# A change to a kernel

A Trainium2 kernel in raw Bass. Each change is traced through the code before it is run; then its result is given, and at the end why.

## The inputs

From the reference program:

~~~python
D_MODEL = 1024
BATCH = 1
SEQ = 256
DEPTH = 4
DEC_BATCH = 8
DEC_SEQ = 1
PAST_LEN = 1024
PAGE_SIZE = 128
N_MIXERS = 3
N_A = (DEPTH + 2) // 3
N_B = (DEPTH + 1) // 3
N_C = DEPTH // 3
EPS = 1e-6
F32 = jnp.float32
M_DINNER = 2 * D_MODEL
M_HEADDIM = 64
M_HEADS = M_DINNER // M_HEADDIM
M_GROUPS = 4
M_DSTATE = 128
M_CONV = 4
M_GN = M_GROUPS * M_DSTATE
M_CONV_DIM = M_DINNER + 2 * M_GN
M_PROJ = M_DINNER + M_CONV_DIM + M_HEADS
M_CHUNK = 128
N_HEADS = 16
HEAD_DIM = D_MODEL // N_HEADS
KV_HEADS = 4
HPG = N_HEADS // KV_HEADS
KV_DIM = KV_HEADS * HEAD_DIM
CMP_BLOCK = 32
CMP_STRIDE = 16
SEL_BLOCK = 64
SEL_TOPK = 16
WINDOW = 512
SEL_QBLK = 32
WIN_QBLK = 128
NSA_PROJ = N_HEADS * HEAD_DIM + 6 * KV_DIM + 3 * N_HEADS
SCALE = HEAD_DIM ** -0.5
REL_BUCKETS = 32
REL_MAX_DIST = 128
H_DK = 128
H_HEADS = D_MODEL // H_DK
H_DV = D_MODEL // H_HEADS
H_CHUNK = 32
MOE_GROUPS = 4
MOE_EPG = 4
MOE_EXPERTS = MOE_GROUPS * MOE_EPG
MOE_TOPK = 2
MOE_FF = 512
~~~

The reference program's inputs, by name, type and shape:

~~~text
x_prompt: float32 [1, 256, 1024]
x_sample: float32 [8, 1, 1024]
state_ssm: float32 [2, 8, 32, 64, 128]
state_conv: float32 [2, 8, 3, 3072]
cache_kv_cmp: float32 [1, 80, 128, 2, 4, 64]
cache_kv_sel: float32 [1, 80, 128, 2, 4, 64]
cache_kv_win: float32 [1, 8, 512, 2, 4, 64]
state_hgrn: float32 [1, 8, 8, 128, 128]
page_table: int32 [8, 8]
norm_g: float32 [4, 2, 1024]
rel_table: float32 [32, 16]
m_w_in: float32 [2, 1024, 5152]
m_conv_w: float32 [2, 4, 3072]
m_conv_b: float32 [2, 3072]
m_dt_bias: float32 [2, 32]
m_a_log: float32 [2, 32]
m_d: float32 [2, 32]
m_norm_g: float32 [2, 2048]
m_w_out: float32 [2, 2048, 1024]
n_w_in: float32 [1, 1024, 2608]
n_q_g: float32 [1, 64]
n_k_g: float32 [1, 3, 64]
n_cmp_pe: float32 [1, 2, 32, 64]
n_cmp_w1: float32 [1, 2, 2048, 64]
n_cmp_w2: float32 [1, 2, 64, 64]
n_w_out: float32 [1, 1024, 1024]
h_w_in: float32 [1, 1024, 4096]
h_lb: float32 [4, 1024]
h_norm_g: float32 [1, 128]
h_w_out: float32 [1, 1024, 1024]
moe_w_rg: float32 [4, 1024, 4]
moe_b_rg: float32 [4, 4]
moe_w_re: float32 [4, 1024, 16]
moe_b_re: float32 [4, 16]
moe_w1: float32 [4, 16, 1024, 512]
moe_w3: float32 [4, 16, 1024, 512]
moe_w2: float32 [4, 16, 512, 1024]
~~~

## The kernel

This version passes the check below. Parts that the changes do not touch are left out, as marked.

~~~python
import math
from contextlib import ExitStack, contextmanager
import numpy as np
import concourse.bass as bass
from concourse import mybir
ALU = mybir.AluOpType
ACT = mybir.ActivationFunctionType
AX = mybir.AxisListType
F32 = mybir.dt.float32
I32 = mybir.dt.int32
U32 = mybir.dt.uint32
D = 1024
LP = 256
NB = 8
T = LP + NB
KT = D // 128
# ... lines 17 to 19 left out
CI = DI // 128
NCH = 24
# ... lines 22 to 35 left out
NE = 16
FF = 512
CAP = 64
UNTAKEN = 1000
# ... lines 40 to 53 left out
def constants():
# ... lines 55 to 80 left out
    c["slot_no"] = np.tile(np.arange(2 * CAP) - UNTAKEN * 1.0, (128, 1))
# ... lines 82 to 88 left out
    off, at = {}, 0
# ... lines 90 to 110 left out
class Count:
    def __init__(self, sem, step=1):
        self.sem, self.step, self.n, self.start = sem, step, 0, 0
        self.turn = 0
    def one(self):
        self.n += self.step
        return self.sem, self.step
    def of(self, i, per, k):
        return self.sem, i * (per * self.step) + (self.start + k * self.step)
    def now(self):
        return self.sem, self.turn + self.n
    def at(self, k):
        return self.sem, self.start + k * self.step
# ... lines 124 to 131 left out
class Core:
    def __init__(self, nc, ctx):
        self.nc, self.ctx, self.counts, self.blocks = nc, ctx, {}, 0
        self.owned, self.spare, self.made = {}, {}, 0
        self.bank = [ctx.enter_context(nc.psum_tensor(f"bank{i}", [128, 512], F32)) for i in range(8)]
    def sb(self, name, shape, dt=F32, ctx=None):
        return (ctx or self.ctx).enter_context(self.nc.sbuf_tensor(name, shape, dt))
    def count(self, name, step=1):
        if name not in self.counts:
            self.counts[name] = Count(self.ctx.enter_context(self.nc.semaphore(name)), step)
        return self.counts[name]
    @contextmanager
    def own(self):
        def count(name, step=1, soft=False):
            if name not in self.owned:
                spare = self.spare.setdefault((step, soft), [])
                if spare:
                    c = spare.pop()
                else:
                    c = Count(self.ctx.enter_context(self.nc.semaphore(f"own_{self.made}")), step)
                    self.made += 1
                c.start, c.soft = c.n, soft
                self.owned[name] = c
            return self.owned[name]
        yield count
# ... lines 157 to 162 stand in the diff
            c.start = c.n
        with self.nc.Block(no_gpsimd_drain=True) as b:
# ... lines 165 to 167 left out
        self.core = core
# ... lines 169 to 203 left out
def build(nc, I, O):
    with ExitStack() as ctx:
        core = Core(nc, ctx)
        sb, count, bank = core.sb, core.count, core.bank
# ... lines 208 to 210 left out
        xT = sb("xT", [128, KT, T])
# ... lines 212 to 217 left out
        def cst(name):
            a, n = coff[name]
            return consts[:, a:a + n]
# ... lines 221 to 223 left out
        ident, ones = cst("ident"), cst("ones")
# ... lines 225 to 263 left out
            def link(ins):
                ins.then_inc(*c.one())
                eng.wait_ge(*c.now())
                return ins
# ... lines 268 to 374 left out
def ssd_layer(env, count, j, layer):
    (nc, core, I, O, W, cst, par, xT, uT, eps, scratch, linker, ident, ones, w_dt) = (
        env[k] for k in ("nc", "core", "I", "O", "W", "cst", "par", "xT", "uT", "eps", "scratch", "linker", "ident", "ones", "w_dt"))
    bank = core.bank
# ... lines 379 to 386 left out
    conv_begun, dec_added, conv_silu = count("conv_begun"), count("dec_added"), count("conv_silu")
# ... lines 388 to 420 left out
    with ExitStack() as st:
        def sb(name, shape, dt=F32):
            return core.sb(n + name, shape, dt, st)
# ... lines 424 to 456 left out
        with core.block() as block:
# ... lines 458 to 856 left out
            def _(dve):
# ... lines 858 to 880 left out
                def step(i):
# ... lines 882 to 895 left out
                def weigh(u):
# ... lines 897 to 901 left out
                    for out, r in ((xdt, 0), (xdd, 32)):
                        ins = nc.vector.tensor_tensor(out[:, u % 2].rearrange("p (h d) -> p h d", h=8), src,
# ... lines 904 to 919 left out
                def take_rows(u):
                    g = u // 2
                    dve.wait_ge(*rows_made.at(u + 1))
                    for i in range(4):
                        k = 4 * g + i
                        ins = nc.vector.scalar_tensor_tensor(out=xbc[:, k, chunk(u)], in0=xbc[:, k, chunk(u)], scalar=par("m_d", j * CI + k),
# ... lines 926 to 1007 left out
                for t in range(KT):
# ... lines 1009 to 1011 left out
                    nc.vector.tensor_tensor(xT[:, t], xT[:, t], part[t % 2], ALU.add).then_inc(*out_added.one())
# ... lines 1013 to 1015 left out
def moe(env, layer):
    (nc, core, I, O, W, cst, par, xT, uT, eps, scratch, linker, ident, ones) = (
        env[k] for k in ("nc", "core", "I", "O", "W", "cst", "par", "xT", "uT", "eps", "scratch", "linker", "ident", "ones"))
    count, bank = core.count, core.bank
    pe_done, act_done, dve_done = (count(n) for n in ("pe_done", "act_done", "dve_done"))
    n = f"e{layer}_"
    TT = 3
    tok0 = (T - 128, 0, 128)
    PAIR = 2 * CAP
    PAIRS = NE // 2
    FOUR = 4
    with ExitStack() as st:
        def sb(name, shape, dt=F32):
            return core.sb(n + name, shape, dt, st)
# ... lines 1030 to 1033 left out
        ahead = sb("ahead", [128, TT * 5, 4, 4])
# ... lines 1035 to 1037 left out
        taken = sb("taken", [128, TT + 1, NE])
        row = sb("row", [128, TT * NE])
# ... lines 1040 to 1048 stand in the diff
        halves = tuple((t, h) for t in range(TT) for h in range(2))
        mark = {}
# ... lines 1051 to 1064 left out
        def in_room(at, shape):
            size = math.prod(shape[1:])
            names = "abcd"[:len(shape) - 1]
            flat = room[0:shape[0], at:at + size]
            return flat.rearrange(f"p ({' '.join(names)}) -> p {' '.join(names)}", **dict(zip(names, shape[1:])))
# ... lines 1070 to 1072 left out
        w_row = in_room(0, [128, TT, 2, CAP])
        from_row = in_room(384, [PAIR, T])
        pos, base = sb("pos", [128, 2, NE]), sb("base", [128, TT, NE])
        held = sb("held", [128, 2, NE])
        spot, jump, bound = (sb(name, [128, 2, PAIRS]) for name in ("spot", "jump", "bound"))
        slot, weight = sb("slot", [128, TT, PAIRS]), sb("weight", [128, TT, PAIRS])
        from_prompt, from_last = sb("from_prompt", [128, 2, CAP]), sb("from_last", [128, 2, CAP], I32)
        xg = in_room(648, [128, EK, PAIR])
        sg = in_room(1672, [PAIR, FF])
        hg = in_room(2184, [PAIR, FF])
# ... lines 1083 to 1088 stand in the diff
            _, full, _, parts, fills = place(number(p, key))
            return full.sem, 16 * parts * (fills + 1)
# ... lines 1091 to 1099 left out
        gate_filled, up_filled, turned, down_filled = count("gate_filled"), count("up_filled"), count("turned"), count("down_filled")
        gathered, back_filled, weights_turned = count("gathered"), count("back_filled"), count("weights_turned")
# ... lines 1102 to 1107 stand in the diff
        norms = [{name: count(f"{name}_{way}") for name in ("x_squared", "x_norm_step")} for way in ("gathered", "dense")]
# ... lines 1109 to 1117 stand in the diff
            for c, total in (("x_squared", KT), ("x_norm_step", 4)):
                gathered_total[norms[0][c]] = dense_total[norms[1][c]] = total
        if layer == 3:
            for way, totals in zip(y_sent, (gathered_total, dense_total)):
                totals[way] = 16 * KT
        def store_y(act, sent, ended):
            for c in range(KT):
                act.wait_ge(*ended(c))
                act.dma_start(O["yT"][:, c], xT[:, c]).then_inc(*sent.one())
        def square_x(act, norm, b, ended):
            for c in range(KT):
                act.wait_ge(*ended(c))
                if c == 0:
                    nc.scalar.activation(x_rs[:, 0:1], eps[:, 0:1], ACT.Sqrt)
                nc.scalar.activation(x_sq[:, c], xT[:, c], ACT.Square).then_inc(*norm["x_squared"].one())
            act.wait_ge(*norm["x_norm_step"].at(1))
            nc.scalar.activation(x_rs[:], bank[b][:, 0:env["QT4"]], ACT.Sqrt, bias=eps[:, 0:1], scale=1.0 / D).then_inc(*norm["x_norm_step"].one())
        def sum_x(pe, norm, b):
# ... lines 1136 to 1138 left out
            mm.then_inc(*norm["x_norm_step"].one())
            env["keep_warm"](ones, xT[:, 0], 2)
            pe.wait_ge(*norm["x_norm_step"].at(3))
            env["spread_quarters"](x_rs[:]).then_inc(*norm["x_norm_step"].one())
        def norm_x(dve, norm):
            dve.wait_ge(*norm["x_norm_step"].at(2))
            nc.vector.reciprocal(x_rs[:], x_rs[:]).then_inc(*norm["x_norm_step"].one())
        def only(norm, *names):
            return tuple(norm[name] for name in names) if layer < 3 else ()
        def stored(way):
            return (y_sent[way],) if layer == 3 else ()
        def leave(eng, totals, counts):
            for c in counts:
                eng.sem_inc(c.sem, totals[c])
        with core.block() as block:
# ... lines 1154 to 1164 left out
            def _(dve):
                link = linker(dve, dve_done)
                TTn = nc.vector.tensor_tensor
# ... lines 1168 to 1188 left out
                link(nc.vector.tensor_reduce(top[:], sets, AX.X, ALU.max))
                link(TTn(ex[:].rearrange("p t g e -> p (t g) e"), sets, top[:].rearrange("p (a o) -> p a o", o=1).to_broadcast([128, TT * 5, 4]), ALU.subtract))
# ... lines 1191 to 1193 left out
                                                    in1=bank[0][:, 0:TT * NE], op0=ALU.mult, op1=ALU.add))
                first, second = slice(0, PAIRS), slice(PAIRS, NE)
# ... lines 1196 to 1206 stand in the diff
                        nc.vector.tensor_tensor(mask[:], numbers, bound, ALU.is_ge).then_inc(*to_row_ready.one())
                def save_places():
# ... lines 1209 to 1212 left out
                def free_places(done):
# ... lines 1214 to 1221 left out
                    link(nc.vector.scalar_tensor_tensor(out=bound[:], in0=spot[:], scalar=-float(CAP), in1=bound[:], op0=ALU.add, op1=ALU.is_ge))
                    link(TTn(bound[:], bound[:], held[:, :, second], ALU.mult))
                    link(TTn(spot[:], spot[:], jump[:], ALU.add))
                    link(TTn(spot[:], spot[:], bound[:], ALU.add))
                    link(TTn(jump[:], taken[:, 1:TT, first], taken[:, 1:TT, second], ALU.add))
                    link(nc.vector.scalar_tensor_tensor(out=spot[:], in0=jump[:], scalar=2.0 * UNTAKEN, in1=spot[:], op0=ALU.mult, op1=ALU.add))
# ... lines 1228 to 1233 stand in the diff
                                            places.to_broadcast([128, NE, NB]), ALU.is_equal).then_inc(*first_rows.one())
                def add_decode(h, p):
                    few = xg[:, 4 * h:4 * h + 4].rearrange("p k (e r) -> p k e r", e=2)[:, :, :, 0:NB]
                    decode = x_dec[:, 4 * h:4 * h + 4].rearrange("p k (e q) r -> p k e (q r)", e=2)[:, :, :, bass.ds(p * NB, NB)]
                    nc.vector.tensor_tensor(few, few, decode, ALU.add).then_inc(*xg_ready.one())
                def fill_first(h):
                    nc.vector.tensor_copy(xg[:, 4 * h:4 * h + 4], bank[X[h]][:].rearrange("p (k r) -> p k r", k=4)).then_inc(*xg_copied.one())
                    dve.wait_ge(*xg_copied.now())
                    add_decode(h, 0)
                def fill(p):
                    def spread(mask):
                        return mask[:].rearrange("p (o e) r -> p o (e r)", o=1).to_broadcast([128, 4, PAIR])
                    dve.wait_ge(*to_row_ready.now())
                    for h in range(2):
                        dve.wait_ge(*gathered.of(p, 2, 3 + h))
                        nc.vector.tensor_tensor(xg[:, 4 * h:4 * h + 4], bank[Y[h]][:].rearrange("p (k r) -> p k r", k=4), spread(from_prompt), ALU.mult) \
                            .then_inc(*xg_copied.one())
                    for h in range(2):
                        dve.wait_ge(*xg_copied.now())
                        nc.vector.tensor_copy(v[:, 0, 7:8], v[:, 0, 5:6])
                        nc.vector.copy_predicated(xg[:, 4 * h:4 * h + 4], spread(from_last), bank[X[h]][:].rearrange("p (k r) -> p k r", k=4)) \
                            .then_inc(*xg_copied.one())
# ... lines 1256 to 1262 stand in the diff
                    link = linker(dve, done)
                    dve.wait_ge(*act_done.at(8))
                    chosen = taken[:, 0:TT].rearrange("p t (g e) -> p t g e", g=4)
                    link(TTn(rank[:, :, 1:5], ex[:, :, 1:5], chosen, ALU.mult))
                    link(nc.vector.tensor_reduce(one(3), rank[:, :, 1:5].rearrange("p t g e -> p t (g e)"), AX.X, ALU.add))
                    link(nc.vector.tensor_reduce(one(4), ex[:, :, 0], AX.X, ALU.add))
                    link(nc.vector.scalar_tensor_tensor(out=one(3), in0=one(3), scalar=1.0, in1=one(4), op0=ALU.max, op1=ALU.mult))
                    link(nc.vector.reciprocal(one(3), one(3)))
# ... lines 1271 to 1278 stand in the diff
                    dve.wait_ge(*gate_ready.of(p, 1, 1))
# ... lines 1280 to 1287 stand in the diff
                        dve.sem_inc(*x_added.one())
                    for h in range(2):
                        dve.wait_ge(*dec_gathered.at(1 + h))
                        nc.vector.tensor_copy(x_dec[:, 4 * h:4 * h + 4].rearrange("p k e r -> p k (e r)"),
                                              bank[DEC[h]][:].rearrange("p (k c) -> p k c", k=4)).then_inc(*dec_kept.one())
                        dve.wait_ge(*dec_kept.at(1 + h))
                        dve.wait_ge(*gathered.at(1 + h))
# ... lines 1295 to 1300 stand in the diff
                    pair(PAIRS - 1, True)
                    if layer < 3:
                        norm_x(dve, norms[0])
                    leave(dve, dense_total, (h_used, weighted, y_used, combT_ready, comb_made, *only(norms[1], "x_norm_step")))
                    return told
                def dense_program():
# ... lines 1307 to 1316 left out
                    with dve.Fori(0, PAIRS // FOUR) as turn, weighted.each(turn, 8 * FOUR, PAIRS // FOUR), h_used.each(turn, 8 * FOUR, PAIRS // FOUR), \
                            y_used.each(turn, 16 * FOUR, PAIRS // FOUR):
                        for p, j in ((p, j) for p in range(FOUR) for j in range(2)):
                            cb = combb[:, bass.ds(turn * FOUR + (p + PAIRS * j), 1)].rearrange("p e t -> p (e t)")
                            for f in range(4):
                                dve.wait_ge(*silu_done.of(turn, 8 * FOUR, 8 * p + 4 * j + f + 1))
# ... lines 1323 to 1325 left out
                            for c in range(8):
                                dve.wait_ge(*y_filled.of(turn, 16 * FOUR, 16 * p + 8 * j + c + 1))
                                if c == 7:
                                    for h in range(2):
                                        dve.sem_inc(*free_of(p, ("moe_w2", h, j)))
# ... lines 1331 to 1337 stand in the diff
                link(nc.vector.tensor_scalar(crowded[:], most[0:1], CROWDED_FROM + 0.5, None, ALU.is_gt))
# ... lines 1339 to 1352 left out
            def _(pe):
# ... lines 1354 to 1362 left out
                nc.tensor.matmul(bank[0][:, 0:(TT + 1) * NE], cst("earlier"), at, start=True, stop=False)
# ... lines 1364 to 1368 left out
                def gather_first(h):
# ... lines 1370 to 1382 stand in the diff
                        mm = nc.tensor.matmul(bank[DEC[h]][:, 128 * c:128 * c + 128], u_nat[:, 0, 4 * h + c], to_first[:].rearrange("p e r -> p (e r)"),
                                              start=True, stop=True)
                    mm.then_inc(*dec_gathered.one())
                def pair(p, last):
                    for h in range(2):
                        pe.wait_ge(*xg_ready.of(p, 2, h + 1))
                        for name, b in (("moe_w1", GATE), ("moe_w3", UP)):
# ... lines 1390 to 1396 stand in the diff
                                    mm = nc.tensor.matmul(bank[b][CAP * j:CAP * j + CAP, :], xg[:, EK // 2 * h + k, CAP * j:CAP * j + CAP],
                                                          rows_of(p, key)[:, k], start=(h + k == 0), stop=(h == 1 and k == EK // 2 - 1))
                                    if k == EK // 2 - 1 and not (h == 1 and j == 1):
# ... lines 1400 to 1420 stand in the diff
                            key = ("moe_w2", f // 2, j)
                            mm = nc.tensor.matmul(bank[Y[c]][CAP * j:CAP * j + CAP, :], hT[:, f, CAP * j:CAP * j + CAP],
# ... lines 1423 to 1428 left out
                    for f in range(2):
                        for c in range(2):
                            if f == 0 and not last:
                                pe.wait_ge(*xg_copied.of(p, 4, 3 + c))
# ... lines 1433 to 1435 left out
                    for c in range(2):
# ... lines 1437 to 1452 stand in the diff
                def gathered_program():
# ... lines 1454 to 1456 left out
                    for p in range(PAIRS - 1):
                        pair(p, False)
                    ahead = pair(PAIRS - 1, True)
# ... lines 1460 to 1463 left out
                def dense_program():
# ... lines 1465 to 1476 left out
                    with pe.Fori(0, PAIRS // FOUR) as turn, h_filled.each(turn, 8 * FOUR, PAIRS // FOUR), y_filled.each(turn, 16 * FOUR, PAIRS // FOUR):
                        for p, j in ((p, j) for p in range(FOUR) for j in range(2)):
# ... lines 1479 to 1481 left out
                            for f in range(4):
                                pe.wait_ge(*h_used.of(turn, 8 * FOUR, 8 * p + 4 * j + f + 1))
# ... lines 1484 to 1489 left out
                            pe.wait_ge(*h_used.of(turn, 8 * FOUR, 2 + 8 * p + 4 * j + 4))
                            for c in range(8):
                                pe.wait_ge(*y_used.of(turn, 16 * FOUR, 16 * p + 8 * j + c + 1))
# ... lines 1493 to 1495 left out
                                                          start=(f == 0), stop=(f == 3))
# ... lines 1497 to 1503 stand in the diff
                    gather_decode(h)
# ... lines 1505 to 1509 left out
                with nc.body(usual, valid_engines=[mybir.EngineType.PE]):
                    ahead = gathered_program()
# ... lines 1512 to 1517 left out
            def _(act):
                nc.scalar.activation(one(6), turned_logits[:, :, 32:33], ACT.Sqrt, bias=eps[:, 0:1], scale=1.0 / D).then_inc(*act_done.one())
                act.wait_ge(*mark["roots"])
                for q, (t, h) in enumerate(halves):
                    if q >= 2:
                        act.wait_ge(*pe_done.at(q - 1))
                    nc.scalar.activation(u_nat[:, t].rearrange("t k (c i) -> t c i k", c=KT)[:, 4 * h:4 * h + 4],
                                         bank[TURN[t][h]][:].rearrange("t (c i k) -> t c i k", c=4, k=EK), ACT.Copy,
# ... lines 1526 to 1553 stand in the diff
                    act.wait_ge(*combT_ready.at(2))
                    act.dma_start(d_comb, combT[:]).then_inc(*comb_spread.one())
                    for k in range(EK):
                        act.wait_ge(*u_turned.at(k + 1))
                        nc.scalar.activation(uT[:, k], bank[4 + k % 4][:, 0:T], ACT.Copy).then_inc(*u_copied.one())
                    act.wait_ge(*comb_spread.now())
                    act.dma_start(combb[:], d_comb.rearrange("(o e) t -> o e t", o=1).to_broadcast([128, NE, T])).then_inc(*comb_spread.one())
                    with act.Fori(0, PAIRS // FOUR) as turn, silu_done.each(turn, 8 * FOUR, PAIRS // FOUR):
                        for p, j in ((p, j) for p in range(FOUR) for j in range(2)):
                            for f in range(4):
                                act.wait_ge(*h_filled.of(turn, 8 * FOUR, 8 * p + 4 * j + f + 1))
# ... lines 1565 to 1568 left out
                                act.wait_ge(*weighted.of(turn, 8 * FOUR, 8 * p + 4 * j + f + 1))
# ... lines 1570 to 1579 left out
                with nc.body(usual, valid_engines=[mybir.EngineType.Activation]):
                    ahead = gathered_program()
# ... lines 1582 to 1589 left out
def nsa_layer(env, count):
    (nc, core, I, O, W, cst, par, xT, uT, eps, scratch, linker, ident, ones) = (
        env[k] for k in ("nc", "core", "I", "O", "W", "cst", "par", "xT", "uT", "eps", "scratch", "linker", "ident", "ones"))
    shared, bank = core.count, core.bank
# ... lines 1594 to 1598 left out
    tile_filled, tile_taken, squared, sums_made = count("tile_filled"), count("tile_taken"), count("squared"), count("sums_made")
    rooted, root_inv, root_spread, normed = count("rooted"), count("root_inv"), count("root_spread"), count("normed")
    tables_made, tables_kept, pe_folded = count("tables_made"), count("tables_kept"), count("pe_folded")
    whole_in = [count(f"whole_in{b}", 16) for b in range(3)]
    cmp_filled, half_kept, hidden, hid_done = count("cmp_filled"), count("half_kept"), count("hidden"), count("hid_done")
    kc_made, vc_made, kc_squared, kc_sums = count("kc_made"), count("vc_made"), count("kc_squared"), count("kc_sums")
    vc_kept, kc_root, kc_spread, kc_normed = count("vc_kept"), count("kc_root"), count("kc_spread"), count("kc_normed")
    q_blocked, part_used, scores_made, rows_kept = count("q_blocked"), count("part_used"), count("scores_made"), count("rows_kept")
# ... lines 1607 to 1615 left out
        count(n) for n in ("vrep_done", "kcp_done", "q_turned", "c_filled", "c_dve", "c_exped", "c_turned", "c_kept"))
# ... lines 1617 to 1622 left out
    with ExitStack() as layer:
        def sb(name, shape, dt=F32, ctx=layer):
            return core.sb("n_" + name, shape, dt, ctx)
# ... lines 1626 to 1648 left out
        with ExitStack() as st:
# ... lines 1650 to 1700 left out
            def load_part(eng, n):
                b, half = seq_of(n), n // (2 * NB)
# ... lines 1703 to 1728 left out
            with core.block() as block:
# ... lines 1730 to 2219 left out
                def _(act):
# ... lines 2221 to 2235 left out
                    def half(k):
# ... lines 2237 to 2247 left out
                    act.wait_ge(*root_inv.at(1))
                    nc.scalar.activation(rsT[0:16], bank[5][0:16, 0:T], ACT.Sqrt, bias=eps[0:16, 1:2], scale=1.0).then_inc(*rooted.one())
                    nc.scalar.activation(rsT[32:40], bank[5][32:40, 0:T], ACT.Sqrt, bias=eps[32:40, 0:1], scale=1 / 64).then_inc(*rooted.one())
                    act.wait_ge(*tables_kept.at(1))
# ... lines 2252 to 2258 left out
                    nc.scalar.activation(kcr[:], bank[6][:], ACT.Sqrt, bias=eps[:, 0:1], scale=1 / 64).then_inc(*kc_root.one())
# ... lines 2260 to 2278 left out
                    nc.scalar.activation(kk[:, 2], bank[2][0:64, 0:64], ACT.Sqrt, bias=eps[0:64, 0:1], scale=1 / 64).then_inc(*kk_root.one())
                    act.wait_ge(*mark["shifted"])
                    nc.scalar.activation(sc, sc, ACT.Exp).then_inc(*c_exped.one())
                    for t in range(2):
# ... lines 2283 to 2288 stand in the diff
        uses = ["vT0", "vT1"] + [f"P{u}{x}" for u in range(m) for x in range(UNITS[u // 2][0] + 1)]
        use_no = {name: q for q, name in enumerate(uses)}
# ... lines 2291 to 2297 left out
        with ExitStack() as st:
# ... lines 2299 to 2303 left out
            with core.block() as block:
# ... lines 2305 to 2350 left out
                def _(pe):
# ... lines 2352 to 2356 left out
                    def scores(u):
# ... lines 2358 to 2361 left out
                        for h in range(2):
                            for g2 in range(2):
                                rows = slice(64 * g2, 64 * g2 + 64)
# ... lines 2365 to 2415 left out
                def _(act):
                    def exps(u):
                        t = UNITS[u // 2][0]
                        act.wait_ge(*added.at(4 * u + 4))
                        for g2 in range(2):
                            for h in range(2):
                                sh = s[:, u % 4, g2, h, 0:128 * (t + 1)]
                                k = 2 * g2 + h
                                ins = nc.scalar.activation(sh, sh, ACT.Exp, bias=stt[:, u % 4, 0, k:k + 1], accum_out=stt[:, u % 4, 1, k:k + 1])
# ... lines 2425 to 2508 left out
    (nc, core, I, O, W, cst, par, xT, uT, eps, scratch, linker, ident, ones) = (
        env[k] for k in ("nc", "core", "I", "O", "W", "cst", "par", "xT", "uT", "eps", "scratch", "linker", "ident", "ones"))
    bank = core.bank
# ... lines 2512 to 2528 left out
    o_squared, o_sums, o_root, o_gated, root_spread, o_normed = (count("o_squared"), count("o_sums"), count("o_root"), count("o_gated"),
                                                                 count("root_spread"), count("o_normed"))
# ... lines 2531 to 2538 left out
        def sb(name, shape, dt=F32):
            return core.sb("h_" + name, shape, dt, st)
# ... lines 2541 to 3080 left out
    I = {k: nc.dram_tensor("in_" + k, a.shape, mybir.dt.from_np(a.dtype), kind="ExternalInput").ap() for k, a in arrays.items()}
# ... lines 3082 to 3085 left out
~~~

## The check

Each version is built for the chip and then run in the instruction-level simulator with its race detector on. The run must end, and the outputs must be finite and agree with the reference within bounds. A version can fail by a data race, a semaphore race, a deadlock, NaN or inf, wrong values, a read of memory that it has not written, or a refusal by the build. The simulator fills memory that was never written with NaN and refuses most reads of bytes that still belong to an earlier tile.

## Change 1, to the kernel above

~~~diff
--- before.py
+++ after.py
@@ -157,6 +157,10 @@
         for c in self.owned.values():
             self.spare[c.step, c.soft].append(c)
         self.owned = {}
+    def retire(self, *names):
+        for name in names:
+            c = self.owned.pop(name)
+            self.spare[c.step, c.soft].append(c)
     @contextmanager
     def block(self):
         for c in list(self.counts.values()) + list(self.owned.values()):
@@ -1040,9 +1044,10 @@
         most = sb("most", [128, 1])
         crowded = sb("crowded", [1, 1], mybir.dt.int32)
         u_nat = sb("u_nat", [128, TT, EK, 128])
-        to_row = sb("to_row", [128, TT, 2, CAP])
+        to_row = sb("to_row", [128, 2, TT, 2, CAP])
         to_first = sb("to_first", [128, NE, NB])
-        room = sb("room", [128, 6144])
+        room = sb("room", [128, 6280])
+        turner, dec_to, dec_sum = sb("turner", [128, 128 + 2 * PAIRS]), sb("dec_to", [128, PAIRS, 32]), sb("dec_sum", [128, D // 4])
         def one(c):
             return v[:, :, c:c + 1]
         turned_logits = bank[1][:, 0:64 * TT].rearrange("p (t c) -> p t c", t=TT)
@@ -1083,6 +1088,14 @@
         hT = in_room(2696, [128, EF, PAIR])
         yg = in_room(3208, [PAIR, D])
         x_dec = in_room(4232, [128, EK, NE, NB])
+        turns, yg_dec, yg_far = in_room(0, [PAIR, 320]), in_room(1672, [PAIR, D]), in_room(5256, [PAIR, D])
+        BACK = 128 + 2 * PAIRS
+        def back_to(t):
+            return turns[:, BACK * (t - 1):BACK * (t - 1) + 128]
+        def weight_in(t, p):
+            a = BACK * (t - 1) + 128 + PAIRS * (t - 1) + p
+            return turns[:, a:a + 1]
+        back_dec = turns[:, 2 * BACK:2 * BACK + 32]
         GATE, UP, HT, SPARE, Y, X = 0, 1, 2, 3, (4, 5), (6, 7)
         DEC, TURN = (HT, SPARE), ((HT, SPARE), X, Y)
         def full_at(p, key):
@@ -1102,6 +1115,7 @@
         gate_ready, hT_ready, yg_ready, from_row_ready = count("gate_ready"), count("hT_ready"), count("yg_ready"), count("from_row_ready")
         hg_ready, xg_ready, x_added, w_row_ready = count("hg_ready"), count("xg_ready"), count("x_added"), count("w_row_ready")
         to_row_ready, first_rows, comb_done = count("to_row_ready"), count("first_rows"), count("comb_done")
+        yg_far_ready, dec_made, dec_added = count("yg_far_ready"), count("dec_made"), count("dec_added")
         dec_gathered, dec_kept, xg_copied = count("dec_gathered"), count("dec_kept"), count("xg_copied")
         comb_made = count("comb_made")
         y_sent = [count("out_sent", 16), count("misc_dma", 16)]
@@ -1109,9 +1123,10 @@
         dense_total = {h_filled: 4 * NE, y_filled: 8 * NE, comb_turned: 1, silu_done: 4 * NE, h_used: 4 * NE + 2, weighted: 4 * NE + 2,
                        y_used: 8 * NE + 4, combT_ready: 2, comb_spread: 32, u_turned: EK, u_copied: EK, comb_made: 6}
         gathered_total = {gate_filled: PAIRS, up_filled: PAIRS, turned: PAIRS, down_filled: 2 * PAIRS, gathered: 2 * PAIRS,
-                          back_filled: KT * PAIRS, weights_turned: PAIRS, gate_ready: PAIRS, hT_ready: PAIRS, yg_ready: 2 * PAIRS,
-                          from_row_ready: PAIRS, hg_ready: PAIRS, xg_ready: 2 * PAIRS, x_added: KT * PAIRS + 4, w_row_ready: PAIRS,
-                          to_row_ready: 3 * (PAIRS - 1), comb_done: 6 + 16, dec_kept: 2, xg_copied: 2 + 4 * (PAIRS - 1)}
+                          back_filled: 4 * (PAIRS - 1) + KT, weights_turned: PAIRS, gate_ready: PAIRS, hT_ready: PAIRS,
+                          yg_ready: 4 * (PAIRS - 1) + 2, yg_far_ready: 2 * (PAIRS - 1), dec_made: PAIRS, dec_added: PAIRS,
+                          from_row_ready: PAIRS, hg_ready: PAIRS, xg_ready: 2 * PAIRS, x_added: 4 + 4 * (PAIRS - 1) + KT, w_row_ready: 1,
+                          to_row_ready: 1 + 3 * (PAIRS - 1), comb_done: 6 + 16 + 5, dec_kept: 2, xg_copied: 2 + 4 * (PAIRS - 1)}
         if layer < 3:
             x_sq = u_nat[:].rearrange("p t k i -> p (t k i)")[:, 0:KT * T].rearrange("p (k t) -> p k t", k=KT)
             x_rs = sb("x_rs", [128, env["QT4"]])
@@ -1196,11 +1211,13 @@
                 rows = row[:].rearrange("p (t e) -> p t e", t=TT)
                 def rows_to_first(ready):
                     place_of = row[:].rearrange("p (t e q) -> p t e q", t=TT, e=2)[:, :, :, 0:1]
-                    nc.vector.tensor_tensor(to_row[:], cst("slot_no")[:, 0:CAP].rearrange("p (a b r) -> p a b r", a=1, b=1).to_broadcast([128, TT, 2, CAP]),
+                    nc.vector.tensor_tensor(to_row[:, 1], cst("slot_no")[:, 0:CAP].rearrange("p (a b r) -> p a b r", a=1, b=1).to_broadcast([128, TT, 2, CAP]),
                                             place_of.to_broadcast([128, TT, 2, CAP]), ALU.is_equal).then_inc(*ready.one())
                 def rows_to(p):
-                    nc.vector.tensor_tensor(to_row[:].rearrange("p t e r -> p t (e r)"), cst("slot_no").rearrange("p (o r) -> p o r", o=1).to_broadcast([128, TT, PAIR]),
+                    nc.vector.tensor_tensor(to_row[:, p % 2].rearrange("p t e r -> p t (e r)"), cst("slot_no").rearrange("p (o r) -> p o r", o=1).to_broadcast([128, TT, PAIR]),
                                             slot[:, :, bass.ds(p, 1)].to_broadcast([128, TT, PAIR]), ALU.is_equal).then_inc(*to_row_ready.one())
+                    if p == 0:
+                        return
                     numbers = cst("slot_no")[:, 0:CAP].rearrange("p (o r) -> p o r", o=1).to_broadcast([128, 2, CAP])
                     for mask, k in ((from_prompt, 0), (from_last, 1)):
                         bound = base[:, k].rearrange("p (e q) -> p e q", e=2)[:, :, bass.ds(p, 1)].to_broadcast([128, 2, CAP])
@@ -1228,6 +1245,12 @@
                     link(nc.vector.scalar_tensor_tensor(out=slot[:], in0=rows[:, :, second], scalar=float(CAP), in1=rows[:, :, first], op0=ALU.add, op1=ALU.min))
                     link(TTn(slot[:, 1:TT], slot[:, 1:TT], spot[:], ALU.min))
                     link(TTn(weight[:], comb[:, :, first], comb[:, :, second], ALU.add))
+                    link(nc.vector.tensor_copy(turner[:, 0:128], ident))
+                    link(nc.vector.tensor_copy(turner[:, 128:128 + PAIRS], weight[:, 1]))
+                    link(nc.vector.tensor_copy(turner[:, 128 + PAIRS:], weight[:, 2]))
+                    link(nc.vector.memset(dec_to[:], 0.0))
+                    link(TTn(dec_to[:, :, 0:NB], ident[:, 128 - NB:128].rearrange("p (o b) -> p o b", o=1).to_broadcast([128, PAIRS, NB]),
+                             weight[:, 0].rearrange("p (a o) -> p a o", o=1).to_broadcast([128, PAIRS, NB]), ALU.mult))
                 def first_places():
                     places = row[:, 0:NE].rearrange("p (e o) -> p e o", o=1)
                     nc.vector.tensor_tensor(to_first[:], cst("slot_no")[:, 0:NB].rearrange("p (o r) -> p o r", o=1).to_broadcast([128, NE, NB]),
@@ -1256,7 +1279,7 @@
                         dve.wait_ge(*xg_copied.now())
                         add_decode(h, p + 1)
                 def rows_from(p):
-                    nc.vector.tensor_tensor(w_row[:].rearrange("p t e r -> p t (e r)"), to_row[:].rearrange("p t e r -> p t (e r)"),
+                    nc.vector.tensor_tensor(w_row[:].rearrange("p t e r -> p t (e r)"), to_row[:, p % 2].rearrange("p t e r -> p t (e r)"),
                                             weight[:, :, bass.ds(p, 1)].to_broadcast([128, TT, PAIR]), ALU.mult).then_inc(*w_row_ready.one())
                     dve.wait_ge(*w_row_ready.now())
                 def combine(done):
@@ -1271,8 +1294,9 @@
                     link(TTn(comb[:].rearrange("p t (g e) -> p t g e", g=4), rank[:, :, 1:5],
                              one(3).rearrange("p t (o e) -> p t o e", o=1).to_broadcast([128, TT, 4, 4]), ALU.mult))
                 def pair(p, last):
-                    rows_from(p)
-                    if not last:
+                    if last:
+                        rows_from(p)
+                    else:
                         rows_to(p + 1)
                     dve.wait_ge(*up_filled.of(p, 1, 1))
                     dve.sem_inc(*free_of(p, ("moe_w3", 1, 1)))
@@ -1280,8 +1304,28 @@
                     nc.vector.tensor_tensor(hg[:], sg[:], bank[UP][:], ALU.mult).then_inc(*hg_ready.one())
                     if not last:
                         fill(p)
+                        dve.wait_ge(*from_row_ready.at(p + 1))
+                        for c in range(2):
+                            dve.wait_ge(*down_filled.at(2 * p + c + 1))
+                            nc.vector.tensor_scalar(yg_far[:, 512 * c:512 * c + 512], bank[Y[c]][:], weight_in(2, p), None, ALU.mult).then_inc(*yg_far_ready.one())
+                        for i, b in enumerate((GATE, UP, HT, SPARE)):
+                            dve.wait_ge(*back_filled.at(4 * p + i + 1))
+                            nc.vector.tensor_tensor(xT[:, 2 * i:2 * i + 2, 0:LP], xT[:, 2 * i:2 * i + 2, 0:LP], bank[b][:].rearrange("p (c t) -> p c t", c=2),
+                                                    ALU.add).then_inc(*x_added.one())
+                        dve.wait_ge(*dec_made.at(p + 1))
+                        made = bank[Y[0]][:, 0:D // 4]
+                        if p == 0:
+                            nc.vector.tensor_copy(dec_sum[:], made).then_inc(*dec_added.one())
+                        else:
+                            dve.wait_ge(*dec_added.at(p))
+                            nc.vector.tensor_tensor(dec_sum[:], dec_sum[:], made, ALU.add).then_inc(*dec_added.one())
+                        return
+                    dve.wait_ge(*dec_made.at(PAIRS))
+                    nc.vector.tensor_tensor(xT[:, :, LP:T], xT[:, :, LP:T], bank[X[0]][:, 0:KT * NB].rearrange("p (c b) -> p c b", c=KT),
+                                            ALU.add).then_inc(*dec_added.one())
+                    dve.wait_ge(*dec_added.at(PAIRS))
                     for c in range(KT):
-                        dve.wait_ge(*back_filled.of(p, KT, c + 1))
+                        dve.wait_ge(*back_filled.at(4 * p + c + 1))
                         nc.vector.tensor_tensor(xT[:, c], xT[:, c], bank[(GATE, UP, HT, SPARE)[c % 4]][:, 0:T], ALU.add).then_inc(*x_added.one())
                 def gathered_program():
                     for _ in range(4):
@@ -1295,6 +1339,8 @@
                         fill_first(h)
                     combine(comb_done)
                     free_places(comb_done)
+                    dve.wait_ge(*comb_done.now())
+                    rows_to(0)
                     for p in range(PAIRS - 1):
                         pair(p, False)
                     told = dve.mark_branch_hint_location()
@@ -1331,7 +1377,7 @@
                                 nc.vector.tensor_tensor(xT[:, c], xT[:, c], bank[4 + c % 4][:, 0:T], ALU.add).then_inc(*y_used.one())
                     if layer < 3:
                         norm_x(dve, norms[1])
-                    leave(dve, gathered_total, (hg_ready, xg_ready, x_added, w_row_ready, to_row_ready, comb_done, dec_kept, xg_copied, *only(norms[0], "x_norm_step")))
+                    leave(dve, gathered_total, (hg_ready, xg_ready, x_added, w_row_ready, to_row_ready, comb_done, yg_far_ready, dec_added, dec_kept, xg_copied, *only(norms[0], "x_norm_step")))
                 first_places()
                 rows_to_first(first_rows)
                 link(nc.vector.tensor_reduce(most[:], bank[0][:, TT * NE:(TT + 1) * NE], AX.X, ALU.max))
@@ -1370,13 +1416,14 @@
                     for c in range(4):
                         for t in (1, 2):
                             mm = nc.tensor.matmul(bank[X[h]][:, PAIR * c:PAIR * c + PAIR], u_nat[:, t, 4 * h + c],
-                                                  to_row[:, t].rearrange("p e r -> p (e r)"), start=(t == 1), stop=(t == 2))
+                                                  to_row[:, 1, t].rearrange("p e r -> p (e r)"), start=(t == 1), stop=(t == 2))
                     if c == 3:
                         mm.then_inc(*gathered.one())
-                def gather(h):
+                def gather(p, h):
                     for t, b in ((1, Y[h]), (2, X[h])):
                         for c in range(4):
-                            mm = nc.tensor.transpose(bank[b][:, PAIR * c:PAIR * c + PAIR], u_nat[:, t, 4 * h + c], to_row[:, t].rearrange("p e r -> p (e r)"))
+                            mm = nc.tensor.transpose(bank[b][:, PAIR * c:PAIR * c + PAIR], u_nat[:, t, 4 * h + c],
+                                                     to_row[:, p % 2, t].rearrange("p e r -> p (e r)"))
                     mm.then_inc(*gathered.one())
                 def gather_decode(h):
                     for c in range(4):
@@ -1390,7 +1437,7 @@
                             for j in range(2):
                                 pe.wait_ge(*full_at(p, (name, h, j)))
                             if h == 0:
-                                pe.wait_ge(*x_added.of(p, KT, 1 if b == GATE else 2))
+                                pe.wait_ge(*x_added.at(4 * p + (1 if b == GATE else 2)))
                             for k in range(EK // 2):
                                 for j in range(2):
                                     key = (name, h, j)
@@ -1400,21 +1447,40 @@
                                         mm.then_inc(*free_of(p, key))
                             if h == 1:
                                 mm.then_inc(*(gate_filled if b == GATE else up_filled).one())
-                    pe.wait_ge(*w_row_ready.of(p, 1, 1))
-                    pe.wait_ge(*x_added.of(p, KT, 4))
-                    for t in range(TT):
-                        mm = nc.tensor.transpose(bank[SPARE][:, tok0[t]:tok0[t] + 128], w_row[:, t].rearrange("p e r -> p (e r)"), ident)
+                    pe.wait_ge(*x_added.at(4 * p + 4))
+                    if last:
+                        pe.wait_ge(*w_row_ready.at(1))
+                        for t in range(TT):
+                            mm = nc.tensor.transpose(bank[SPARE][:, tok0[t]:tok0[t] + 128], w_row[:, t].rearrange("p e r -> p (e r)"), ident)
+                    else:
+                        if p == 0:
+                            pe.wait_ge(*comb_done.at(6 + 16 + 5))
+                        pe.wait_ge(*to_row_ready.at(3 * p + 1))
+                        for t in (1, 2):
+                            nc.tensor.matmul(bank[SPARE][:, BACK * (t - 1):BACK * t], to_row[:, p % 2, t].rearrange("p e r -> p (e r)"), turner[:],
+                                             start=True, stop=True)
+                        mm = nc.tensor.matmul(bank[SPARE][:, 2 * BACK:2 * BACK + 32], to_row[:, p % 2, 0].rearrange("p e r -> p (e r)"), dec_to[:, p],
+                                              start=True, stop=True)
                     mm.then_inc(*weights_turned.one())
-                    if not last:
-                        pe.wait_ge(*to_row_ready.of(p, 3, 1))
-                        gather(0)
+                    if last:
+                        pe.wait_ge(*dec_added.at(PAIRS - 1))
+                        for c in range(KT):
+                            rows = slice(32 * (c // 2), 32 * (c // 2) + 32)
+                            mm = nc.tensor.matmul(bank[X[0]][:, NB * c:NB * c + NB], dec_sum[rows, 128 * (c % 2):128 * (c % 2) + 128],
+                                                  ident[rows, 32 * (c // 2):32 * (c // 2) + NB], start=True, stop=True)
+                        mm.then_inc(*dec_made.one())
+                    else:
+                        pe.wait_ge(*to_row_ready.at(3 * p + 2))
+                        if p:
+                            pe.wait_ge(*dec_added.at(p))
+                        gather(p + 1, 0)
                     pe.wait_ge(*hg_ready.of(p, 1, 1))
-                    pe.wait_ge(*x_added.of(p, KT, 3))
+                    pe.wait_ge(*x_added.at(4 * p + 3))
                     for f in range(EF):
                         mm = nc.tensor.transpose(bank[HT][:, PAIR * f:PAIR * f + PAIR], hg[:, f:FF:EF], ident)
                     mm.then_inc(*turned.one())
                     if not last:
-                        gather(1)
+                        gather(p + 1, 1)
                     pe.wait_ge(*hT_ready.of(p, 1, 1))
                     def down(f, c):
                         for j in range(2):
@@ -1437,16 +1503,32 @@
                         for f in (2, 3):
                             mm = down(f, c)
                         mm.then_inc(*down_filled.one())
-                    ahead = None
-                    if last:
-                        pe.addr_align(256, max_nops=8)
-                        ahead = pe.mark_branch_hint_location()
+                    if not last:
+                        pe.wait_ge(*from_row_ready.at(p + 1))
+                        for i, b in enumerate((GATE, UP, HT, SPARE)):
+                            if i % 2 == 0:
+                                pe.wait_ge(*yg_ready.at(4 * p + 1 + i))
+                                pe.wait_ge(*yg_far_ready.at(2 * p + 1 + i // 2))
+                            pe.wait_ge(*x_added.at(4 * p + i + 1))
+                            for c in (2 * i, 2 * i + 1):
+                                for t, rows in ((1, yg), (2, yg_far)):
+                                    o = LP * (c % 2) + 128 * (t - 1)
+                                    mm = nc.tensor.transpose(bank[b][:, o:o + 128], rows[:, 128 * c:128 * c + 128], back_to(t))
+                            mm.then_inc(*back_filled.one())
+                        pe.wait_ge(*yg_ready.at(4 * p + 4))
+                        for g in range(4):
+                            mm = nc.tensor.matmul(bank[Y[0]][32 * g:32 * g + 32, 0:D // 4], back_dec, yg_dec[:, D // 4 * g:D // 4 * g + D // 4],
+                                                  start=True, stop=True)
+                        mm.then_inc(*dec_made.one())
+                        return
+                    pe.addr_align(256, max_nops=8)
+                    ahead = pe.mark_branch_hint_location()
                     for c in range(KT):
                         if c % 4 == 0:
-                            pe.wait_ge(*yg_ready.of(p, 2, 1 + c // 4))
+                            pe.wait_ge(*yg_ready.at(4 * p + 1 + c // 4))
                         if c == 0:
-                            pe.wait_ge(*from_row_ready.of(p, 1, 1))
-                        pe.wait_ge(*x_added.of(p, KT, c + 1))
+                            pe.wait_ge(*from_row_ready.at(p + 1))
+                        pe.wait_ge(*x_added.at(4 * p + c + 1))
                         nc.tensor.matmul(bank[(GATE, UP, HT, SPARE)[c % 4]][:, 0:T], yg[:, 128 * c:128 * c + 128],
                                          from_row[:], start=True, stop=True).then_inc(*back_filled.one())
                     return ahead
@@ -1497,7 +1579,7 @@
                                 mm.then_inc(*y_filled.one())
                     if layer < 3:
                         sum_x(pe, norms[1], 1)
-                    leave(pe, gathered_total, (gate_filled, up_filled, turned, down_filled, gathered, back_filled, weights_turned))
+                    leave(pe, gathered_total, (gate_filled, up_filled, turned, down_filled, gathered, back_filled, weights_turned, dec_made))
                 pe.wait_ge(*first_rows.at(1))
                 pe.wait_ge(*act_done.at(3))
                 for h in range(2):
@@ -1526,28 +1608,37 @@
                                          scale=v[:, t, 5:6]).then_inc(*act_done.one())
                 act.wait_ge(*mark["exponents"])
                 nc.scalar.activation(ex[:], ex[:], ACT.Exp).then_inc(*act_done.one())
-                def pair(p):
+                def pair(p, last):
                     act.wait_ge(*gate_filled.of(p, 1, 1))
                     act.sem_inc(*free_of(p, ("moe_w1", 1, 1)))
                     nc.scalar.activation(sg[:], bank[GATE][:], ACT.Silu).then_inc(*gate_ready.one())
                     act.wait_ge(*weights_turned.of(p, 1, 1))
-                    nc.scalar.activation(from_row[:], bank[SPARE][:, 0:T], ACT.Copy).then_inc(*from_row_ready.one())
+                    if last:
+                        nc.scalar.activation(from_row[:], bank[SPARE][:, 0:T], ACT.Copy).then_inc(*from_row_ready.one())
+                    else:
+                        nc.scalar.activation(turns[:], bank[SPARE][:, 0:320], ACT.Copy).then_inc(*from_row_ready.one())
                     act.wait_ge(*turned.of(p, 1, 1))
                     nc.scalar.activation(hT[:], bank[HT][:].rearrange("p (f r) -> p f r", f=EF), ACT.Copy).then_inc(*hT_ready.one())
                     for c in range(2):
                         act.wait_ge(*down_filled.of(p, 2, c + 1))
                         if c == 1:
                             act.sem_inc(*free_of(p, ("moe_w2", 1, 1)))
-                        nc.scalar.activation(yg[:, 512 * c:512 * c + 512], bank[Y[c]][:], ACT.Copy).then_inc(*yg_ready.one())
+                        half = slice(512 * c, 512 * c + 512)
+                        if last:
+                            nc.scalar.activation(yg[:, half], bank[Y[c]][:], ACT.Copy).then_inc(*yg_ready.one())
+                        else:
+                            act.wait_ge(*from_row_ready.at(p + 1))
+                            nc.scalar.activation(yg[:, half], bank[Y[c]][:], ACT.Copy, scale=weight_in(1, p)).then_inc(*yg_ready.one())
+                            nc.scalar.activation(yg_dec[:, half], bank[Y[c]][:], ACT.Copy).then_inc(*yg_ready.one())
                 def gathered_program():
                     for p in range(PAIRS - 1):
-                        pair(p)
+                        pair(p, False)
                     ahead = act.mark_branch_hint_location()
-                    pair(PAIRS - 1)
+                    pair(PAIRS - 1, True)
                     if layer < 3:
-                        square_x(act, norms[0], 4, lambda c: x_added.at(4 + KT * (PAIRS - 1) + c + 1))
+                        square_x(act, norms[0], 4, lambda c: x_added.at(4 * PAIRS + c + 1))
                     else:
-                        store_y(act, y_sent[0], lambda c: x_added.at(4 + KT * (PAIRS - 1) + c + 1))
+                        store_y(act, y_sent[0], lambda c: x_added.at(4 * PAIRS + c + 1))
                     leave(act, dense_total, (silu_done, comb_spread, u_copied, *only(norms[1], "x_squared"), *stored(1)))
                     return ahead
                 def dense_program():
@@ -2283,6 +2374,7 @@
                         act.wait_ge(*c_turned.at(t + 1))
                         nc.scalar.copy(p32T[:, t].rearrange("p g q -> p (g q)"), bank[1 + t][:]).then_inc(*c_kept.one())
             W.used += used_slots
+        core.retire("squared", "rooted", "root_inv", "root_spread", "normed", "tables_made", "tables_kept", "pe_folded", "scores_made", "hidden")
         UNITS = [(t, p, br) for t, p in ((1, 0), (1, 1), (0, 0), (0, 1)) for br in range(2)]
         n = len(UNITS)
         m = 2 * n
~~~

### Trace

1. The hunks, in order.
- `retire` returns named counts to `spare`.
- `to_row` gains a parity dimension; `room` goes from 6144 to 6280; `turner`, `dec_to` and `dec_sum` are new.
- `turns` (0..320), `yg_dec` (1672..2696) and `yg_far` (5256..6280) are new views of `room`.
- Counts `yg_far_ready`, `dec_made`, `dec_added` are new; the totals are rewritten.
- DVE: `rows_to(0)`, five more links in `free_places`, scaled `yg_far`, four x adds per pair, decode sums.
- PE: weight turns as matmuls into SPARE, back transposes, decode matmuls into `Y[0]`, a final decode turn into `X[0]`.
- ACT: `turns`, scaled `yg`, plain `yg_dec`.
- The nsa layer retires ten counts.

2. Space and bounds. Growth per partition is 1536 (`to_row`) + 544 (`room`) + 576 + 1024 + 1024 = 4704 bytes. The total cannot be formed from the printed lines. `yg_far` ends at 5256+1024 = 6280, exactly the room. `BACK` is 144, so `turns` is 288+32 = 320 columns. `weight_in(1,p)` is 128+p and `weight_in(2,p)` is 280+p, at most 287. With `turner` columns 128..135 = `weight[:,1]` and 136..143 = `weight[:,2]`, the second block puts the t=2 weights at 144+136 = 280. The indices agree.

3. Does `yg_dec` overwrite live `sg` or `hg`? It covers both. ACT writes it after `down_filled`. PE reaches that after `hg_ready` (DVE has read `sg`) and after the `turned` transposes have read `hg`. In the next trip ACT writes `sg` after `gate_filled` of p+1, whose matmuls follow the decode matmuls that read `yg_dec`. The Trainium skill states that matmuls start and complete in program order. DVE's next `hg` write waits for `up_filled`, later still. Closed both ways.

4. `turns` against `w_row` (0..384). At p=7 DVE runs `rows_from(7)`. It has already waited for `back_filled.at(28)` and `dec_made.at(7)`; PE reached `dec_made.at(7)` after `yg_ready.at(28)` and `yg_far_ready.at(14)`. All readers on ACT, DVE and PE are covered. Within the loop, ACT rewrites `turns` after `weights_turned`, which follows the previous trip's PE reads and the same ready counts. `from_row` starts at 384, clear of `turns`.

5. `to_row` parity. `gather_first` reads side 1. `rows_to(0)` writes side 0 after `comb_done.now()`. `rows_to(1)` overwrites side 1 after DVE's waits on `gathered.at(1 + h)`. For p=4, `rows_to(5)` replaces rows 3, last read before `dec_made.at(4)`, for which DVE waited. Increments: `rows_to(0)` gives 1 and `rows_to(1)` gives 2, 3, 4. PE waits 3p+1 for rows p (1, 4, ..., 19) and 3p+2 for the first write of p+1. The total is 1+21 = 22, as declared.

6. Values of the back path. Does a transpose against `back_to(t)` give an ordinary selection? The matmul makes `back_to[slot, token] = to_row[token, slot]`. `slot` is one number per token, so each token column has at most one 1. The same style of operand already serves `gather`. Pair 0 is now derived from `slot`, including the `spot` fill, rather than from `rows_to_first`. Taken tokens keep their row numbers in the printed min lines. Filler tokens have `taken` zero, so a weight of zero is expected; `comb` multiplies `ex` by `chosen`. The left-out lines of `free_places` are not judged.

7. Decode values. Tile 0 starts at token 136, so decode token b sits in partition 120+b, and `ident[:, 120:128]` selects it. `dec_to` is zeroed first, so rows 8..31 of every group are zero rather than unwritten. `back_dec` [128,32] times 256 columns lands at partitions 32g, filling all 128. The final turn uses `dec_sum[32g.., 128(c%2)..]` for c = 2g + c%2 with identity columns 32g..32g+7, giving channel by batch in `X[0]` columns 8c..8c+7. Correct.

8. x adds. Each p below 7 adds four `x_added`, the last adds eight: 4+28+8 = 40. GATE waits 4p+1: at p=1 that is 5, the first add of trip 0. At p=7 it is 29, and c=4 waits 33, the add at c=0. `square_x` waits 32+c+1, the last trip's value. The read after write of `xT` on DVE passes through PE's `x_added` wait and then `back_filled`. The decode columns close on `dec_added.at(8)`.

9. Other counts. `yg_ready` is 28+2 and the last waits are 29 and 30. `yg_far_ready` is 14, `dec_made` 8, `dec_added` 8. `comb_done` is 6+21 = 27, matching 6+16+5. The `leave` tuples gain the three new counts on their incrementing engines.

10. Deadlock? In trip 0, PE computes gate and up, waits for `comb_done` 27, turns weights, then gathers half 0. DVE makes `hg`, so PE turns it and gathers half 1. `fill(0)` releases `down`; ACT scales; DVE makes `yg_far`; PE turns back; DVE adds. No cycle. `gather` into `Y[0]` waits for `dec_added.at(p)`, so the decode sum has been read. In the last trip PE waits for 7 before `down`.

11. Two engines on `Y[c]`. ACT reads it twice and DVE reads it for `yg_far`, each after `down_filled`, with nothing ordering them. The Trainium skill (PSUM) says even two reads of one bank and quadrant collide on silicon. For the check, a race means conflicting bytes, and two reads alter none; whether its detector also flags read against read is not shown. The final decode turn likewise writes `X[0]` from row tiles 0, 32, 64, 96, a hazard the same page names; all of it is one engine's ordered stream. Both remain risks.

12. `retire` runs between two blocks. `count` sets `c.start = c.n` on reuse and the next block resets it again. A later use of a retired variable would collide; the printed second-phase lines show none.

13. Forecast: the arithmetic and ordering hold everywhere printed. The riskiest new access is the unordered double read of `Y[c]`; later writes are closed by `pe.wait_ge(*yg_ready.at(4 * p + 4))` and the `yg_far_ready` wait. A pass is expected, with a bank conflict the main alternative.

Verdict before the run: it passes the check (chance of passing: 69 in 100).

### Result

The version failed with a data race.

~~~text
PsumBankConflict: PSUM bank conflict (core 0): Activation READ(bank4) and the earlier DVE READ(bank4) both use PSUM bank 4, partitions 0-31, and nothing orders them: the earlier instruction is DVE instruction #432 and engine Activation is only synchronized with DVE instructions through #425.
Prior Instruction I-2717 : DVE TensorScalarPtr wait:S[down_filled]>=1 out=[dt.float32@e0_room_set+5256:[[6280, 128], [1, 512]]] in=[dt.float32@bank4_set:[[512, 128], [1, 512]], dt.float32@e0_room_set+280:[[6280, 128], [1, 1]]] op0=AluOpType.mult reverse0=False op1=AluOpType.bypass reverse1=False apply_transpose=False is_tensor_scalar_addr=False is_scalar_tensor_tensor=False is_tensor_tensor_scan=False negate_second_output=False  update:S[yg_far_ready]++1
Current Instruction I-5968 : ACT Activation wait:S[from_row_ready]>=1 out=[dt.float32@e0_room_set+3208:[[6280, 128], [1, 512]]] in=[dt.float32@bank4_set:[[512, 128], [1, 512]], 0, dt.float32@e0_room_set+128:[[6280, 128], [1, 1]], 0] func=ActivationFunctionType.Copy  update:S[yg_ready]++1
~~~

## Trying a fix

Step 11 found this: bank 4 is `Y[0]`; DVE #432, scaling into `yg_far` (5256), and Activation's copy into `yg` (3208) share only `down_filled`. A repair must order DVE after both Activation reads of each half. Step 11's four row tiles writing `X[0]` also need mending.

~~~diff
--- before.py
+++ after.py
@@ -1307,5 +1307,5 @@
                         dve.wait_ge(*from_row_ready.at(p + 1))
                         for c in range(2):
-                            dve.wait_ge(*down_filled.at(2 * p + c + 1))
+                            dve.wait_ge(*yg_ready.at(4 * p + 2 * c + 2))
                             nc.vector.tensor_scalar(yg_far[:, 512 * c:512 * c + 512], bank[Y[c]][:], weight_in(2, p), None, ALU.mult).then_inc(*yg_far_ready.one())
                         for i, b in enumerate((GATE, UP, HT, SPARE)):
@@ -1466,5 +1466,5 @@
                         pe.wait_ge(*dec_added.at(PAIRS - 1))
                         for c in range(KT):
-                            rows = slice(32 * (c // 2), 32 * (c // 2) + 32)
+                            rows = slice(0, 128)
                             mm = nc.tensor.matmul(bank[X[0]][:, NB * c:NB * c + NB], dec_sum[rows, 128 * (c % 2):128 * (c % 2) + 128],
                                                   ident[rows, 32 * (c // 2):32 * (c // 2) + NB], start=True, stop=True)
~~~

ACT raises `yg_ready` to 4p+2c+2 after its second read of half c, itself behind `down_filled`, so DVE follows both. ACT waits for nothing later from DVE, so no cycle arises, and no total changes. The decode turn now contracts all 128 finite rows of `dec_sum`; identity zeros drop the other groups. The main risk is a fault hidden later, in the new decode path or `retire`. Chance of passing: 77 in 100.

The patched version passed the check.

The pass confirms that DVE's read, placed behind both ACT reads of each half, clears the conflict; the patched version was not run on a chip. This cures the fault and gives up the overlap of these reads. The full-row decode turn was not tested alone. "share only `down_filled`" is false: both also wait for `from_row_ready`. "A repair must order DVE after both Activation reads" is too strict: the rule asks only that the reads be ordered, and Activation waiting for DVE's read would clear the conflict as well. "ACT waits for nothing later from DVE" holds only within the trip's down halves: the next `gate_filled` lies behind PE's `x_added` wait.

## Why change 1 failed

The deciding rule is in the message and in the Trainium skill (PSUM): two engines may not use one bank and quadrant at once, reads included. Before the change the down results in `Y[c]` had one reader, ACT's copy into `yg`; the change added a DVE reader behind the same `down_filled`. The skill measured `PSUM_COLLISION` and wrong data for ScalarE-read with VectorE-read, so a chip would be harmed if the reads overlap. This kernel on a chip: not run.

The trace in hindsight. Step 11 found the exact pair and then discounted it for the check on a false ground: "a race means conflicting bytes, and two reads alter none". The detector counts a bank conflict between two reads as a failure, and the step itself cited the rule that two reads collide. It had seen the pair "with nothing ordering them", yet kept it as a risk instead of forecasting a failure. Step 10's "ACT scales; DVE makes `yg_far`" gives an order that no line of the failing version enforces, and step 13's "ordering hold everywhere printed" is false.

Step 11 also named the row-tile hazard of the final decode turn, but answered it with "one engine's ordered stream", which is no cure across row tiles. The same page says that different row tiles may not write one bank at the same time, and measured errors at 4 or more fp32 columns. Here `dec_sum[rows, ...]` starts at partitions 0, 32, 64 and 96 and writes 8 columns each into `X[0]`. That is a likely second chip fault, which the check did not report. In the patched version each matmul contracts all 128 rows, so no separate row tiles remain in that turn; zeros of `ident` leave the values as they were.

To carry over. When a change gives a second engine a read of a PSUM bank that another engine already reads, look for a wait, direct or through other engines, that orders the two readers one way or the other, since read against read in one bank and quadrant is a conflict.
